# Expert result rows: store moved from ordered block DMAs on the sync queue to per-row indirect scatters on the GpSimd queue

A Trainium2 kernel in raw Bass, reviewed for correctness before it was run.

## The reference

~~~python
import math
import jax, jax.numpy as jnp
from jax import lax
import numpy as np
D_MODEL = 1024
BATCH = 1
SEQ = 512
DEPTH = 1
CHUNK = 64
QBLOCK = 128
A_HEADS = 8
A_HEAD_DIM = 64
A_WIDTH = A_HEADS * A_HEAD_DIM
KV_RANK = 128
IDX_HEADS = 8
IDX_DIM = 64
IDX_TOPK_MAX = 256
IDX_W_SCALE = (IDX_HEADS ** -0.5) * (IDX_DIM ** -0.5)
ATTN_SCALE = A_HEAD_DIM ** -0.5
NUM_BUCKETS = 32
MAX_DISTANCE = 128
B_HEADS = 4
B_KEY_DIM = 128
B_VAL_DIM = 128
B_WIDTH = B_HEADS * B_VAL_DIM
B_FDIM = B_HEADS * B_KEY_DIM
COL_AQ = A_WIDTH
COL_CKV = KV_RANK
COL_IQ = IDX_HEADS * IDX_DIM
COL_IK = IDX_DIM
COL_IW = IDX_HEADS
COL_HQ = B_FDIM
COL_HF = B_FDIM
COL_HI = B_WIDTH
COL_HG = B_WIDTH
IN_WIDTH = COL_AQ + COL_CKV + COL_IQ + COL_IK + COL_IW + COL_HQ + COL_HF + COL_HI + COL_HG
SPLIT_POINTS = (
    COL_AQ,
    COL_AQ + COL_CKV,
    COL_AQ + COL_CKV + COL_IQ,
    COL_AQ + COL_CKV + COL_IQ + COL_IK,
    COL_AQ + COL_CKV + COL_IQ + COL_IK + COL_IW,
    COL_AQ + COL_CKV + COL_IQ + COL_IK + COL_IW + COL_HQ,
    COL_AQ + COL_CKV + COL_IQ + COL_IK + COL_IW + COL_HQ + COL_HF,
    COL_AQ + COL_CKV + COL_IQ + COL_IK + COL_IW + COL_HQ + COL_HF + COL_HI,
)
N_EXPERTS = 64
TOP_K = 8
N_GROUPS = 8
TOPK_GROUPS = 4
EXPERT_DIM = 256
SHARED_DIM = 256
ROUTED_SCALE = 2.5
MOE_BLOCK = 512
DEEPNORM_ALPHA = (2 * DEPTH) ** 0.25
DEEPNORM_BETA = (8 * DEPTH) ** -0.25
kernel_name = "hybrid_dsa_hgrn2_moe_deepnorm_adaln"
def _layernorm(x, g, b, eps=1e-5):
    xf = x.astype(jnp.float32)
    mu = jnp.mean(xf, -1, keepdims=True)
    var = jnp.mean(jnp.square(xf - mu), -1, keepdims=True)
    return ((xf - mu) * lax.rsqrt(var + eps) * g + b).astype(x.dtype)
def _rmsnorm(x, g, eps=1e-6):
    xf = x.astype(jnp.float32)
    return (xf * lax.rsqrt(jnp.mean(xf * xf, -1, keepdims=True) + eps) * g).astype(x.dtype)
def _t5_bucket(rel):
    nb = NUM_BUCKETS // 2
    max_exact = nb // 2
    ret = jnp.where(rel > 0, nb, 0)
    n = jnp.abs(rel)
    nf = jnp.maximum(n, 1).astype(jnp.float32)
    large = max_exact + (jnp.log(nf / max_exact) / math.log(MAX_DISTANCE / max_exact)
                         * (nb - max_exact)).astype(jnp.int32)
    large = jnp.minimum(large, nb - 1)
    return ret + jnp.where(n < max_exact, n, large)
def _dsa_attention(q, c_kv, iq, ik, iw, w_uk, w_uv, rel_bias):
    B, S = q.shape[0], q.shape[1]
    n_blk = S // QBLOCK
    k_sel = min(IDX_TOPK_MAX, S // 4)
    q_lat = jnp.einsum('bshd,hdr->bshr', q, w_uk)
    key_pos = jnp.arange(S, dtype=jnp.int32)
    def blocks(a):
        return a.reshape((B, n_blk, QBLOCK) + a.shape[2:]).swapaxes(0, 1)
    def one_block(args):
        j, qb, iqb, iwb = args
        q_pos = j * QBLOCK + jnp.arange(QBLOCK, dtype=jnp.int32)
        limit = (q_pos // CHUNK + 1) * CHUNK
        rel = jax.nn.relu(jnp.einsum('bthd,bsd->bths', iqb, ik))
        idx_score = jnp.einsum('bth,bths->bts', iwb, rel).astype(jnp.float32)
        admissible = key_pos[None, :] < limit[:, None]
        idx_score = jnp.where(admissible[None], idx_score, -jnp.inf)
        _, sel = lax.top_k(idx_score, k_sel)
        valid = sel < limit[None, :, None]
        c_sel = jax.vmap(lambda cc, ii: cc[ii])(c_kv, sel)
        bias = rel_bias[_t5_bucket(sel - q_pos[None, :, None])]
        logits = (jnp.einsum('bthr,btkr->bthk', qb, c_sel).astype(jnp.float32) * ATTN_SCALE
                  + jnp.transpose(bias, (0, 1, 3, 2)).astype(jnp.float32))
        logits = jnp.where(valid[:, :, None, :], logits, -jnp.inf)
        p = jax.nn.softmax(logits, axis=-1).astype(c_sel.dtype)
        o_lat = jnp.einsum('bthk,btkr->bthr', p, c_sel)
        return jnp.einsum('bthr,hre->bthe', o_lat, w_uv).reshape(B, QBLOCK, A_WIDTH)
    out = lax.map(one_block, (jnp.arange(n_blk, dtype=jnp.int32), blocks(q_lat), blocks(iq), blocks(iw)))
    return out.swapaxes(0, 1).reshape(B, S, A_WIDTH)
def _chunked_gla(q, k, v, logf):
    B, S, H, DK = q.shape
    DV = v.shape[-1]
    n = S // CHUNK
    def to_chunks(a):
        return a.reshape(B, n, CHUNK, H, a.shape[-1]).transpose(1, 0, 3, 2, 4)
    causal = jnp.tril(jnp.ones((CHUNK, CHUNK), dtype=bool))
    def step(state, inp):
        qc, kc, vc, gc = inp
        b = jnp.cumsum(gc, axis=2)
        diff = b[:, :, :, None, :] - b[:, :, None, :, :]
        decay = jnp.exp(jnp.where(causal[:, :, None], diff, -jnp.inf))
        att = jnp.einsum('bhtd,bhsd,bhtsd->bhts', qc, kc, decay)
        o = jnp.einsum('bhts,bhsv->bhtv', att, vc) + jnp.einsum('bhtd,bhdv->bhtv', qc * jnp.exp(b), state)
        b_last = b[:, :, -1:, :]
        state = (jnp.exp(b_last[:, :, 0, :])[..., None] * state
                 + jnp.einsum('bhsd,bhsv->bhdv', kc * jnp.exp(b_last - b), vc))
        return state, o
    state0 = jnp.zeros((B, H, DK, DV), jnp.float32)
    _, o = lax.scan(step, state0, (to_chunks(q), to_chunks(k), to_chunks(v), to_chunks(logf)))
    return o.transpose(1, 0, 3, 2, 4).reshape(B, S, H, DV)
def _hgrn2(hq, hf, hi, hg, lb, gnorm_g):
    B, S = hq.shape[0], hq.shape[1]
    q = jax.nn.silu(hq.astype(jnp.float32)).reshape(B, S, B_HEADS, B_KEY_DIM)
    zf = hf.astype(jnp.float32)
    logf = jnp.logaddexp(jnp.log(lb), jnp.log1p(-lb) + jax.nn.log_sigmoid(zf))
    k = (1.0 - jnp.exp(logf)).reshape(B, S, B_HEADS, B_KEY_DIM)
    logf = logf.reshape(B, S, B_HEADS, B_KEY_DIM)
    v = hi.astype(jnp.float32).reshape(B, S, B_HEADS, B_VAL_DIM)
    o = _chunked_gla(q, k, v, logf)
    o = _rmsnorm(o, gnorm_g) * jax.nn.silu(hg.astype(jnp.float32)).reshape(B, S, B_HEADS, B_VAL_DIM)
    return o.reshape(B, S, B_WIDTH).astype(hq.dtype)
def _moe(u, w_router, router_bias, w_gate, w_up, w_down, ws_gate, ws_up, ws_down):
    B, S, D = u.shape
    T = B * S
    t = u.reshape(T, D)
    scores = jax.nn.sigmoid((t @ w_router).astype(jnp.float32))
    sel_scores = scores + router_bias.astype(jnp.float32)
    grp = sel_scores.reshape(T, N_GROUPS, N_EXPERTS // N_GROUPS)
    grp_score = jnp.sum(lax.top_k(grp, 2)[0], axis=-1)
    _, top_g = lax.top_k(grp_score, TOPK_GROUPS)
    g_mask = jnp.any(top_g[..., None] == jnp.arange(N_GROUPS)[None, None, :], axis=1)
    e_mask = jnp.repeat(g_mask, N_EXPERTS // N_GROUPS, axis=1)
    _, top_e = lax.top_k(jnp.where(e_mask, sel_scores, -jnp.inf), TOP_K)
    w = jnp.take_along_axis(scores, top_e, axis=1)
    w = w / jnp.sum(w, -1, keepdims=True) * ROUTED_SCALE
    gates = jnp.zeros((T, N_EXPERTS), jnp.float32).at[jnp.arange(T)[:, None], top_e].set(w)
    n_blk = -(-T // MOE_BLOCK)
    pad = n_blk * MOE_BLOCK - T
    tp = jnp.pad(t, ((0, pad), (0, 0))).reshape(n_blk, MOE_BLOCK, D)
    gp = jnp.pad(gates, ((0, pad), (0, 0))).reshape(n_blk, MOE_BLOCK, N_EXPERTS).astype(t.dtype)
    def expert_block(args):
        xb, gb = args
        h = jax.nn.silu(jnp.einsum('td,edf->tef', xb, w_gate)) * jnp.einsum('td,edf->tef', xb, w_up)
        return jnp.einsum('tef,efd->td', h * gb[:, :, None], w_down)
    routed = lax.map(expert_block, (tp, gp)).reshape(n_blk * MOE_BLOCK, D)[:T]
    shared = (jax.nn.silu(t @ ws_gate) * (t @ ws_up)) @ ws_down
    return (routed + shared).reshape(B, S, D)
def setup_inputs(seed: int = 0) -> dict:
    key = jax.random.key(seed)
    ks = jax.random.split(key, 26)
    L, D = DEPTH, D_MODEL
    nrm = jax.random.normal
    f32 = jnp.float32
    return {
        "x": nrm(ks[0], (BATCH, SEQ, D), f32),
        "c": nrm(ks[1], (BATCH, D), f32),
        "w_ada": nrm(ks[2], (L, D, 6 * D), f32) * (0.1 * D ** -0.5),
        "b_ada": nrm(ks[3], (L, 6 * D), f32) * 0.02,
        "w_in": nrm(ks[4], (L, D, IN_WIDTH), f32) * D ** -0.5,
        "kv_norm_g": 1.0 + 0.02 * nrm(ks[5], (L, KV_RANK), f32),
        "w_uk": nrm(ks[6], (L, A_HEADS, A_HEAD_DIM, KV_RANK), f32) * KV_RANK ** -0.5,
        "w_uv": nrm(ks[7], (L, A_HEADS, KV_RANK, A_HEAD_DIM), f32) * (DEEPNORM_BETA * KV_RANK ** -0.5),
        "rel_bias": nrm(ks[8], (NUM_BUCKETS, A_HEADS), f32) * 0.5,
        "hgrn_lb": nrm(ks[9], (L, B_FDIM), f32),
        "gnorm_g": 1.0 + 0.02 * nrm(ks[10], (L, B_VAL_DIM), f32),
        "w_out": nrm(ks[11], (L, D, D), f32) * (DEEPNORM_BETA * D ** -0.5),
        "ln1_g": 1.0 + 0.02 * nrm(ks[12], (L, D), f32),
        "ln1_b": 0.02 * nrm(ks[13], (L, D), f32),
        "w_router": nrm(ks[14], (L, D, N_EXPERTS), f32) * D ** -0.5,
        "router_bias": 0.01 * nrm(ks[15], (L, N_EXPERTS), f32),
        "w_gate": nrm(ks[16], (L, N_EXPERTS, D, EXPERT_DIM), f32) * D ** -0.5,
        "w_up": nrm(ks[17], (L, N_EXPERTS, D, EXPERT_DIM), f32) * D ** -0.5,
        "w_down": nrm(ks[18], (L, N_EXPERTS, EXPERT_DIM, D), f32) * (DEEPNORM_BETA * EXPERT_DIM ** -0.5),
        "ws_gate": nrm(ks[19], (L, D, SHARED_DIM), f32) * D ** -0.5,
        "ws_up": nrm(ks[20], (L, D, SHARED_DIM), f32) * D ** -0.5,
        "ws_down": nrm(ks[21], (L, SHARED_DIM, D), f32) * (DEEPNORM_BETA * SHARED_DIM ** -0.5),
        "ln2_g": 1.0 + 0.02 * nrm(ks[22], (L, D), f32),
        "ln2_b": 0.02 * nrm(ks[23], (L, D), f32),
    }
def reference(x, c, w_ada, b_ada, w_in, kv_norm_g, w_uk, w_uv, rel_bias, hgrn_lb, gnorm_g, w_out,
              ln1_g, ln1_b, w_router, router_bias, w_gate, w_up, w_down, ws_gate, ws_up, ws_down,
              ln2_g, ln2_b):
    B, S, D = x.shape
    lbs = jnp.cumsum(jax.nn.softmax(hgrn_lb.astype(jnp.float32), axis=0), axis=0)
    lbs = jnp.clip(lbs - lbs[0:1], 0.0, 1.0 - 1e-6)
    cond = jax.nn.silu(c)
    for l in range(DEPTH):
        mod = cond @ w_ada[l] + b_ada[l]
        sh1, sc1, g1, sh2, sc2, g2 = jnp.split(mod, 6, axis=-1)
        u = x * (1.0 + sc1[:, None]) + sh1[:, None]
        z = u @ w_in[l]
        aq, ckv, iq, ik, iw, hq, hf, hi, hg = jnp.split(z, SPLIT_POINTS, axis=-1)
        ya = _dsa_attention(
            aq.reshape(B, S, A_HEADS, A_HEAD_DIM),
            _rmsnorm(ckv, kv_norm_g[l]),
            iq.reshape(B, S, IDX_HEADS, IDX_DIM),
            ik,
            iw * IDX_W_SCALE,
            w_uk[l], w_uv[l], rel_bias)
        yb = _hgrn2(hq, hf, hi, hg, lbs[l], gnorm_g[l])
        y = jnp.concatenate([ya, yb], axis=-1) @ w_out[l]
        x = _layernorm(DEEPNORM_ALPHA * x + (1.0 + g1[:, None]) * y, ln1_g[l], ln1_b[l])
        u = x * (1.0 + sc2[:, None]) + sh2[:, None]
        y = _moe(u, w_router[l], router_bias[l], w_gate[l], w_up[l], w_down[l],
                 ws_gate[l], ws_up[l], ws_down[l])
        x = _layernorm(DEEPNORM_ALPHA * x + (1.0 + g2[:, None]) * y, ln2_g[l], ln2_b[l])
    return x
_drawn_inputs = setup_inputs
def setup_inputs(seed=0):
    import zlib
    import numpy as np
    out = dict(_drawn_inputs(seed))
    spreads = {}
    factors = {'kv_norm_g': 5.013, 'gnorm_g': 2.901, 'ln2_g': 2.823, 'ln2_b': 2.909}
    for name, (base, spread) in spreads.items():
        noise = np.random.default_rng([zlib.crc32(name.encode()), seed]).standard_normal(out[name].shape)
        drawn = base * np.exp(spread * noise) if base else spread * noise
        out[name] = __import__('jax').numpy.asarray(drawn.astype(out[name].dtype))
    for name, factor in factors.items():
        out[name] = (out[name] * factor).astype(out[name].dtype)
    return out
~~~

## The kernel before

This version passed the check below.

Parts that the change does not touch are left out, as marked.

~~~python
from contextlib import ExitStack
import concourse.bass as bass
import numpy as np
from concourse import mybir
F32 = mybir.dt.float32
BF16 = mybir.dt.bfloat16
F32R = mybir.dt.float32r
I32 = mybir.dt.int32
ALU = mybir.AluOpType
ACT = mybir.ActivationFunctionType
AX_X = mybir.AxisListType.X
P = 128
T, D = 512, 1024
NT = T // P
KD = D // P
HA, DA, R = 8, 64, 128
TOPK = 128
HB, DK = 4, 128
NE, ED, NG, TG, EK = 64, 256, 8, 4, 8
KF = ED // P
ALPHA = 2.0 ** 0.25
ATTN_SCALE = DA ** -0.5
IDX_SCALE = (8 ** -0.5) * (64 ** -0.5)
ROUTED_SCALE = 2.5
NEG = -1.0e30
FILL = -3.0e38
TAKEN = -3.4e38
RING = 4
W = 512
NBIAS = 640
LEVELS = [64, 32, 16, 8, 4, 2, 1]
MAXPASS = NT
UNROLL = 4
J3 = 4
OOB = 4096
# ... lines 36 to 52 left out
def build(nc, x, c, w_ada, b_ada, w_in, kv_norm_g, w_uk, w_uv, rel_bias, hgrn_lb, gnorm_g, w_out,
# ... lines 54 to 64 left out
    mods_d = nc.dram_tensor("mod_rows", (8, W), F32).ap()
    vbias_d = nc.dram_tensor("bias_by_position", (HA, P, NBIAS), F32).ap()
    u2_d = nc.dram_tensor("u2_rows", (T, D), F32).ap()
    y_d = nc.dram_tensor("expert_rows", (T * EK + P, D), F32).ap()
    with ExitStack() as ctx:
        def sb(name, shape, dt=F32, at=ctx):
            return at.enter_context(nc.sbuf_tensor(name, shape, dt))
        def sem(name):
            return ctx.enter_context(nc.semaphore(name))
        ps = [ctx.enter_context(nc.psum_tensor(f"ps{i}", [P, 512], F32)) for i in range(8)]
# ... lines 75 to 140 left out
        PT = big1[:].rearrange("p a (h n) -> p a h n", n=P)
# ... lines 142 to 173 left out
        SHARED = 1
# ... lines 175 to 276 left out
        ROWS, ROWS_EARLY = 8, 6
# ... lines 278 to 285 left out
        NSTEP = NT * HA + 4
        X_BANK = [0, 4, 5, 6, 1, 2, 3, 4]
        QL_ORDER = [4, 5, 6, 7, 3, 0, 1, 2]
        r_read = sem("r_read")
        u2_ready = sem("u2_ready")
        def normalise(dve, step, r, dst, t):
# ... lines 292 to 297 left out
            step.wait()
            dve.tensor_scalar(stat[:, 32:33], stat[:, 17:18], 1e-5, None, ALU.add).then_inc(r_ready, 1)
            dve.wait_ge(r_std, t + 1)
            step(dve.reciprocal(stat[:, 34:35], stat[:, 33:34]))
# ... lines 302 to 304 left out
        NB = UNROLL * 6
        ON_DVE = 2
        ON_PE = EK - ON_DVE
        DIAGS = 12
# ... lines 309 to 314 left out
        tri8_ready = sem("tri8_ready")
        gu_done = sem("gu_done")
        silu_ready = sem("silu_ready")
        h_ready = sem("h_ready")
# ... lines 319 to 323 left out
        y2_done = sem("y2_done")
        y2_left = sem("y2_left")
        y2_right = sem("y2_right")
        x1_scaled = sem("x1_scaled")
        sum_scaled = sem("sum_scaled")
        sum_ready = sem("sum_ready")
        hot_ready = sem("hot_ready")
        idx_done = sem("idx_done")
        low_ready = sem("low_ready")
        idx_ready = sem("idx_ready")
        xg_zero = sem("xg_zero")
        gathered = [sem(f"gathered{i}") for i in range(2)]
        xt2_done = sem("xt2_done")
        xt2_act = sem("xt2_act")
        xt2_dve = sem("xt2_dve")
        w_full = [sem(f"w_full{i}") for i in range(UNROLL)]
        gu_full = [sem(f"gu_full{i}") for i in range(UNROLL)]
        xt_raw_ready = sem("xt_raw_ready")
        gu_hi_ready = sem("gu_hi_ready")
        gu_lo_ready = sem("gu_lo_ready")
        y_stored = sem("y_stored")
        yg_loaded = [sem(f"yg_loaded{i}") for i in range(NB // 2)]
        yg_added = sem("yg_added")
        yg_summed = sem("yg_summed")
        diag_ready = sem("diag_ready")
        tile_taken = sem("tile_taken")
        scale_ready = sem("scale_ready")
        normed = sem("normed")
        row_out = sem("row_out")
        last_out = sem("last_out")
        out_stored = sem("out_stored")
        tri8 = sb("tri8", [P, 64])
        cnt = sb("cnt", [P, MAXPASS, NE])
        base = sb("base", [P, MAXPASS, NE])
        grow = sb("grow", [P, MAXPASS * NE])
        base_i = sb("base_i", [1, MAXPASS * NE], I32)
        yg = wx[:].rearrange("p a b d -> p (a b) d")
        diag = xT
        def pair_loaded(eng, m):
            eng.wait_ge(yg_loaded[m % NB // 2], 32 * (m // NB + 1))
        wg_v = w_gate[0].rearrange("e (p j) n -> e p (j n)", j=KD)
        wu_v = w_up[0].rearrange("e (p j) n -> e p (j n)", j=KD)
        wd_v = w_down[0].rearrange("e (p j) n -> e p (j n)", j=KF)
        VIRT = NT
        def slot_weights(s):
            w = wx[:, s, :, :].rearrange("p a n -> p (a n)")
            return (w[:, 0:2048].rearrange("p (j n) -> p j n", j=KD), w[:, 2048:4096].rearrange("p (j n) -> p j n", j=KD),
                    w[:, 4096:6144].rearrange("p (j n) -> p j n", j=KF))
        def gate_up_weights(s):
            return wx[:, s, 0:4, :].rearrange("p a n -> p (a n)").rearrange("p (k j n) -> p k j n", k=2, j=KD)
        def flat_weights(s):
            w = wx[:, s, :, :].rearrange("p a n -> p (a n)")
            return w[:, 0:2048], w[:, 2048:4096], w[:, 4096:6144]
        def steps(eng):
            eng.wait_ge(route_ready, 1)
            more = eng.value_load(nit[0:1, 0:1], min_val=0, max_val=(MAXPASS - 1) * NE)
            return eng.snap(more + NE)
        def sync_tail(sp):
            sp.wait_ge(rows_used, ROWS)
# ... lines 383 to 385 left out
            def load(s, e, parts=range(3)):
                for k in parts:
                    dst, src = flat_weights(s)[k], (wg_v, wu_v, wd_v)[k]
                    sp.dma_start(dst, src[e] if isinstance(e, int) else src[bass.ds(e, 1)].rearrange("o p n -> (o p) n"))\
                        .then_inc(w_full[s] if k == 2 else gu_full[s], 16)
            for t in range(NT):
                if t == NT - 1:
                    sp.wait_ge(wo_done, NT)
                    load(0, 0)
                sp.wait_ge(u2_ready, t + 1)
                sp.dma_start(u2_d[t * P:(t + 1) * P, :], u2[:, t % 2, :]).then_inc(u2_stored[t % 2], 16)
            sp.wait_ge(x1_ready, NT)
            load(2, 2, (0, 1))
            load(3, 3, (1, 2))
            sp.wait_ge(gu_done, VIRT)
            for b_ in range(2):
                sp.wait_ge(gathered[b_], 16)
            load(1, 1, (0, 1))
            load(2, 2, (2,))
            load(3, 3, (0,))
            sp.wait_ge(y2_done, VIRT)
            load(1, 1, (2,))
            n_steps = steps(sp)
            def store(u, row, waits, stored):
                sp.wait_ge(y_stored, stored)
                sp.wait_ge(y2_left, waits)
                sp.wait_ge(y2_right, waits)
                sp.dma_start(y_d[bass.ds(row, P), :], yb_[:, u % 2, :]).then_inc(y_stored, 16)
            def first_row(col):
                return sp.value_load(base_i[0:1, bass.ds(col, 1)], min_val=0, max_val=T * EK)
            n16 = sp.snap(n_steps * 16)
            with sp.Fori(0, n_steps - UNROLL, UNROLL) as i:
                i16 = sp.snap(i * 16)
                for u in range(UNROLL):
                    done = sp.snap(i + (VIRT + u + 1))
                    stored = sp.snap(i16 + (u + 4) * 16)
                    row = first_row(i + u)
                    e = sp.snap((i + (UNROLL + u)) % NE)
                    sp.wait_ge(gu_done, done)
                    load(u, e, (0, 1))
                    sp.wait_ge(y2_done, done)
                    load(u, e, (2,))
                    store(u, row, done, stored)
            for u in range(UNROLL):
                done = sp.snap(n_steps + (VIRT + u + 1 - UNROLL))
                row = first_row(n_steps + (u - UNROLL))
                stored = n16 + u * 16
                done = sp.snap(sp.to_reg(done), min_val=1, max_val=1024)
                store(u, row, done, stored)
            sp.dma_start(lnrow[:, 0, :], ln2_g[0:1, :].broadcast_to([P, D])).then_inc(ln_loaded, 16)
            sp.dma_start(lnrow[:, 1, :], ln2_b[0:1, :].broadcast_to([P, D])).then_inc(ln_loaded, 16)
            for t in range(NT):
                if t < NT - 1:
                    sp.wait_ge(row_out, t + 1)
                else:
                    sp.wait_ge(last_out, 1)
                sp.dma_start(out_t[:, t, :], x1[:, t, :]).then_inc(out_stored, 16)
            sp.wait_ge(out_stored, 16 * NT)
        def pool_tail(pool):
            pool.wait_ge(u2t_done, 2 * NT)
            pool.memset(tri8[:], 1.0).then_inc(tri8_ready, 1)
            pool.wait_ge(tri8_ready, 1)
            v = tri8[:].rearrange("p (a b) -> p a b", b=NG)
            pool.affine_select(out=v, in_=v, compare_op=ALU.is_gt, fill=0.0, base=0, pattern=[[1, NG], [-1, NG]],
                               channel_multiplier=0).then_inc(tri8_ready, 1)
            pool.memset(xg[:, 0, :], 0.0).then_inc(xg_zero, 1)
            pool.memset(xg[:, 1, :], 0.0).then_inc(xg_zero, 1)
            pool.memset(posr[:, :, MAXPASS * NE:], -1.0e6).then_inc(xg_zero, 1)
            pool.memset(yb_[:, 0, 0:1], 0.0).then_inc(y_stored, 32)
            pool.memset(yb_[:, 1, 0:1], 0.0).then_inc(y_stored, 32)
            for t in range(2):
                pool.wait_ge(u2_stored[t], 32)
            pool.wait_ge(xg_zero, 3)
            def gather(col, buf, bound=T - 1):
                pool.indirect_dma_start(out=xg[:, buf, :], out_offset=None, in_=u2_d[:, :],
                                        in_offset=bass.IndirectOffsetOnAxis(ap=idx[:, col:col + 1], axis=0),
                                        bounds_check=bound, oob_is_err=False).then_inc(gathered[buf], 16)
            for k in range(2):
                pool.wait_ge(idx_ready, k + 1)
                gather(k, k)
            n_steps = steps(pool)
            last, zero = pool.alloc_register("last_row"), pool.alloc_register("row_zero")
            pool.reg_mov(zero, 0)
            def expert(i, u):
                pool.wait_ge(idx_ready, i + (u + 3))
                pool.reg_add(last, zero, T - 1)
                gather((u + 2) % 4, u % 2, last)
            for u in range(UNROLL):
                expert(0, u)
                pool.wait_ge(y2_left, VIRT)
                pool.wait_ge(y2_right, VIRT)
                pool.wait_ge(x1_scaled, u + 1)
                pool.tensor_tensor(acc[:, u, :], acc[:, u, :], mods[:, 3, :], ALU.mult).then_inc(sum_scaled, 1)
                pool.wait_ge(sum_scaled, u + 1)
                pool.tensor_tensor(acc[:, u, :], acc[:, u, :], x1[:, u, :], ALU.add).then_inc(sum_ready, 1)
            with pool.Fori(UNROLL, n_steps, UNROLL) as i:
                for u in range(UNROLL):
                    expert(i, u)
            pool.wait_ge(y_stored, 16 * n_steps + 64)
            for b_ in range(2):
                pool.wait_ge(gathered[b_], 8 * n_steps + 16)
            for s in range(UNROLL):
                pool.wait_ge(w_full[s], 4 * n_steps)
                pool.wait_ge(gu_full[s], 8 * n_steps)
            pool.reg_add(last, zero, T * EK - 1)
            for m in range(NT * EK):
                if m >= NB:
                    t, k = (m - NB) // EK, (m - NB) % EK
                    if k < ON_DVE:
                        pool.wait_ge(yg_added, t + 1)
                    else:
                        pool.wait_ge(yg_summed, ON_PE * t + (k - ON_DVE) // 2 * 2 + 2)
                pool.indirect_dma_start(out=yg[:, m % NB, :], out_offset=None, in_=y_d[0:T * EK, :],
                                        in_offset=bass.IndirectOffsetOnAxis(ap=slot8i[:, m:m + 1], axis=0),
                                        bounds_check=last, oob_is_err=False).then_inc(yg_loaded[m % NB // 2], 16)
        def act_tail(act):
            def weights_high(s):
                act.activation(wd_hi[:], flat_weights(s)[2], ACT.Copy).then_inc(wd_hi_ready, 1)
            def gate_up_high(s, loaded, used):
                act.wait_ge(gu_full[s], loaded)
                if used is not None:
                    act.wait_ge(gu_done, used)
                act.activation(gu_hi[:], gate_up_weights(s)[:, :, 0:J3, :], ACT.Copy).then_inc(gu_hi_ready, 1)
            def rows_high(n):
# ... lines 510 to 513 left out
            def silu_gate(n, u):
                act.wait_ge(gu_done, n + 1)
                if not isinstance(n, int) or n >= 2:
                    act.wait_ge(ht_done, n - 1)
                act.activation(hs[:, u % 2, :], ps[u % 2][:, 0:ED], ACT.Silu).then_inc(silu_ready, 1)
            def turned(n, u):
                act.wait_ge(ht_done, n + 1)
                if not isinstance(n, int) or n >= 2:
                    act.wait_ge(y2_done, n - 1)
                act.activation(hT_hi[:, u % 2, :, :], ps[4][:, 0:ED].rearrange("p (j n) -> p j n", n=P),
                               ACT.Copy).then_inc(ht_ready, 1)
            def shared_out(t):
                act.wait_ge(y2_done, t + 1)
                act.wait_ge(u2_stored[0], 32)
                act.wait_ge(u2_stored[1], 32)
                act.activation(acc[:, t, 0:512], ps[6][:], ACT.Copy).then_inc(y2_left, 1)
                act.activation(acc[:, t, 512:1024], ps[7][:], ACT.Copy).then_inc(y2_right, 1)
            silu_gate(0, 0)
            silu_gate(1, 1)
# ... lines 533 to 536 left out
            act.wait_ge(x1_ready, NT)
            gate_up_high(0, 32, None)
            silu_gate(2, 2)
            silu_gate(3, 3)
# ... lines 541 to 546 left out
            def expert(i, u, more=True):
                first = isinstance(i, int)
                if not first or u >= 1:
                    act.wait_ge(y2_done, i + (VIRT + u - 1))
                    act.wait_ge(w_full[(u - 1) % UNROLL], 4 * i + (16 if u >= 1 else 0))
                    weights_high((u - 1) % UNROLL)
                    turned(i + (VIRT + u - 1), u - 1)
                silu_gate(i + (VIRT + u), u)
                rows_high(i + (u + 1))
                if more:
                    gate_up_high((u + 1) % UNROLL, 8 * i + (32 if u < UNROLL - 1 else 64), i + (VIRT + u + 1))
            for u in range(UNROLL):
                expert(0, u)
                act.activation(x1[:, u, :], x1[:, u, :], ACT.Copy, scale=ALPHA).then_inc(x1_scaled, 1)
            with act.Fori(UNROLL, n_steps - UNROLL, UNROLL) as i:
                for u in range(UNROLL):
                    expert(i, u)
            tail = act.snap(act.to_reg(n_steps - UNROLL), min_val=NE - UNROLL, max_val=MAXPASS * NE)
            for u in range(UNROLL):
                expert(tail, u, u < UNROLL - 1)
            act.wait_ge(y2_done, n_steps + (VIRT - 1))
            act.wait_ge(w_full[UNROLL - 1], 4 * n_steps)
            weights_high(UNROLL - 1)
            turned(n_steps + (VIRT - 1), UNROLL - 1)
            def diagonals(t):
                for d in range(ON_PE * t, ON_PE * (t + 1)):
                    if d >= DIAGS:
                        act.wait_ge(yg_summed, d - DIAGS + 1)
                    g = t * EK + ON_DVE + d % ON_PE
                    act.activation(diag[:, d % DIAGS, :], ident[:], ACT.Copy, scale=gate8[:, g:g + 1]).then_inc(diag_ready, 1)
            act.wait_ge(gu_done, n_steps + VIRT)
            act.wait_ge(xt2_dve, n_steps + 1)
            act.wait_ge(xt2_act, n_steps + 1)
# ... lines 580 to 591 left out
        def pe_tail(pe, turn_u2, router):
            def gate_up(n, u, s, lhs):
                if not isinstance(n, int) or n >= 2:
                    pe.wait_ge(h_ready, n - 1)
                for k, w in enumerate(slot_weights(s)[0:2]):
                    for j in range(KD):
                        mm = pe.matmul(ps[u % 2][:, k * ED:(k + 1) * ED], lhs(j), w[:, j, :],
                                       start=(j == 0), stop=(j == KD - 1))
                mm.then_inc(gu_done, 1)
            def gate_up_split(n, u):
                pe.wait_ge(h_ready, n - 1)
                pe.wait_ge(gu_full[u], n * 8 + (32 - 8 * (VIRT + u)))
                raw = gate_up_weights(u)
                bank = ps[u % 2][:].rearrange("p (k n) -> p k n", n=ED)
                for j in range(J3, KD):
                    pe.matmul(bank, xT_raw[:, j - J3, :], raw[:, :, j, :], start=(j == J3), stop=False)
                pe.wait_ge(xt2_dve, n - VIRT + 1)
                pe.wait_ge(gu_lo_ready, n - VIRT + 1)
                for j in range(J3):
                    for k, (a, w) in enumerate(((xT_hi, gu_hi), (xT_hi, gu_lo[u]), (xT_lo, gu_hi))):
                        mm = pe.matmul(bank, a[:, j, :], w[:, :, j, :], start=False, stop=(j == J3 - 1 and k == 2))
                mm.then_inc(gu_done, 1)
            def turn_h(n, u):
                pe.wait_ge(h_ready, n + 1)
                if not isinstance(n, int) or n >= 1:
                    pe.wait_ge(ht_lo_ready, n)
                for j in range(KF):
                    mm = pe.transpose(ps[4][:, j * P:(j + 1) * P], hs[:, u % 2, j::KF], ident[:])
                mm.then_inc(ht_done, 1)
            def down(n, u, s, weights):
                pe.wait_ge(ht_lo_ready, n + 1)
                pe.wait_ge(wd_ready, weights)
                if not isinstance(n, int) or n >= 1:
                    pe.wait_ge(y2_left, n)
                    pe.wait_ge(y2_right, n)
                hi, lo = (w[:].rearrange("p (j n) -> p j n", j=KF) for w in (wd_hi, wd_lo[s]))
                passes = [(a, w, j) for j in range(KF) for a, w in ((hT_hi, hi), (hT_hi, lo), (hT_lo, hi))]
# ... lines 629 to 633 left out
            def places():
                pe.wait_ge(mask_ready, 1)
                for t in range(NT):
                    for q in range(t):
                        pe.matmul(ps[2][:, t * NE:(t + 1) * NE], onesb[:], maskb[:, q, :], start=(q == 0), stop=False)
                    pe.matmul(ps[2][:, t * NE:(t + 1) * NE], trib[:], maskb[:, t, :], start=(t == 0), stop=True)
                for t in range(NT):
                    mm = pe.matmul(ps[3][:, 0:NE], onesb[:], maskb[:, t, :], start=(t == 0), stop=(t == NT - 1))
                mm.then_inc(pos_done, 1)
            def tokens_of(n, k):
                pe.wait_ge(hot_ready, n + 1)
                if not isinstance(n, int) or n >= 1:
                    pe.wait_ge(idx_ready, n)
                for t in range(NT):
                    mm = pe.matmul(ps[5][:, 0:2], sel1[:, k % 2, t, :], tok[:, t, :], start=(t == 0), stop=(t == NT - 1))
                mm.then_inc(idx_done, 1)
            def turn_rows(buf):
# ... lines 651 to 653 left out
                mm.then_inc(xt2_done, 1)
            def shared_gate_up(t, first=0, last=2 * KD):
                if first == 0 and t >= 2:
                    pe.wait_ge(h_ready, t - 1)
# ... lines 658 to 661 left out
                if last == 2 * KD:
                    mm.then_inc(gu_done, 1)
            pe.wait_ge(shared_loaded, 48)
            turn_u2(NT - 1)
# ... lines 666 to 714 left out
        def dve_tail(dve, step):
            sc, sel, gs, m_, tmp, tmp2 = (rt[:, k, :] for k in range(6))
            G = NT * NG
# ... lines 718 to 744 left out
            dve.wait_ge(tri8_ready, 2)
            seq(dve.tensor_scalar(sc, sc, 1.0, None, ALU.add))
            seq(dve.reciprocal(sc, sc))
            seq(dve.tensor_tensor(sel.rearrange("p (t e) -> p t e", e=NE), sc.rearrange("p (t e) -> p t e", e=NE),
# ... lines 749 to 763 left out
            seq(dve.tensor_reduce(gs[:, G:2 * G], tmp.rearrange("p (g h) -> p g h", h=NG), AX_X, ALU.add))
            seq(dve.tensor_scalar(gs[:, 2 * G:3 * G], gs[:, G:2 * G], float(TG), None, ALU.is_lt))
            seq(dve.tensor_scalar(gs[:, 3 * G:4 * G], gs[:, 2 * G:3 * G], -1.0, -FILL, ALU.add, ALU.mult))
            grouped = lambda a: a.rearrange("p (g e) -> p g e", e=8)
# ... lines 768 to 774 left out
            step.wait()
            seq(dve.tensor_scalar(m_, sel, TAKEN, None, ALU.is_equal))
            dve.tensor_copy(maskb[:].rearrange("p t e -> p (t e)"), m_).then_inc(mask_ready, 1)
            turned_low(0, 0)
            gate_times_up(1, 1)
            gf, ak = gates[:].rearrange("p t e -> p (t e)"), akey[:].rearrange("p t e -> p (t e)")
            flat = lambda a: a[:].rearrange("p r e -> p (r e)")
            e_rows = lambda a: a.unsqueeze(1).broadcast_to([P, NT, NE])
            by_e = lambda a: a.rearrange("p (t e) -> p t e", e=NE)
            SHIFT = 1.0e6
            def shifted_places():
                dve.wait_ge(pos_done, 1)
                dve.wait_ge(xg_zero, 3)
                seq(dve.scalar_tensor_tensor(out=tmp2, in0=m_, scalar=SHIFT, in1=ps[2][:, 0:NT * NE], op0=ALU.mult, op1=ALU.add))
                seq(dve.tensor_scalar(posr[:, :, 0:NE], by_e(tmp2), -SHIFT, None, ALU.add))
            def counts():
                for r in range(MAXPASS):
                    step(dve.tensor_scalar(cnt[:, r, :], ps[3][:, 0:NE], float(-P * r), 0.0, ALU.add, ALU.max))
                seq(dve.tensor_reduce(grp[0:1, 40:41], ps[3][0:1, 0:NE], AX_X, ALU.max))
            def passes():
                for r in range(1, MAXPASS):
                    step(dve.tensor_scalar(posr[:, :, r * NE:(r + 1) * NE], by_e(tmp2), -SHIFT - P * r, None, ALU.add))
                seq(dve.tensor_scalar(cnt[:], cnt[:], float(P), None, ALU.min))
                seq(dve.tensor_copy(grow[:], ones[:, 0:1].broadcast_to([P, MAXPASS * NE])))
                seq(dve.tensor_tensor_scan(flat(base), grow[:], flat(cnt), 0.0, ALU.mult, ALU.add))
                seq(dve.tensor_tensor(flat(base), flat(base), flat(cnt), ALU.subtract))
                seq(dve.tensor_copy(base_i[:], base[0:1].rearrange("p r e -> p (r e)")))
                seq(dve.tensor_scalar(grp[0:1, 41:42], grp[0:1, 40:41], float(P), None, ALU.is_gt))
                for k in (2, 3):
                    seq(dve.tensor_scalar(grp[0:1, 42:43], grp[0:1, 40:41], float(k * P), None, ALU.is_gt))
                    seq(dve.tensor_tensor(grp[0:1, 41:42], grp[0:1, 41:42], grp[0:1, 42:43], ALU.add))
                dve.tensor_scalar(nit[0:1, 0:1], grp[0:1, 41:42], float(NE), None, ALU.mult).then_inc(route_ready, 1)
            def gate_values():
                seq(dve.tensor_tensor(gf, sc, m_, ALU.mult))
                seq(dve.tensor_reduce(grp[:, 32:36], gates[:], AX_X, ALU.add))
                seq(dve.reciprocal(grp[:, 36:40], grp[:, 32:36]))
                seq(dve.scalar_tensor_tensor(out=gates[:], in0=gates[:], scalar=ROUTED_SCALE,
                                             in1=grp[:, 36:40].unsqueeze(2).broadcast_to([P, NT, NE]), op0=ALU.mult, op1=ALU.mult))
            def slot_keys():
                seq(dve.scalar_tensor_tensor(out=by_e(tmp), in0=by_e(tmp2), scalar=1.0 - SHIFT, in1=e_rows(base[:, 0, :]),
                                             op0=ALU.add, op1=ALU.add))
                for r in range(1, MAXPASS):
                    seq(dve.tensor_tensor(cnt[:, 0, :], base[:, r, :], base[:, r - 1, :], ALU.subtract))
                    seq(dve.tensor_scalar(cnt[:, 0, :], cnt[:, 0, :], float(-P), None, ALU.add))
                    seq(dve.scalar_tensor_tensor(out=by_e(sel), in0=by_e(tmp2), scalar=SHIFT + P * r,
                                                 in1=e_rows(cnt[:, 0, :]), op0=ALU.is_ge, op1=ALU.mult))
                    seq(dve.tensor_tensor(tmp, tmp, sel, ALU.add))
                seq(dve.tensor_tensor(ak, tmp, m_, ALU.mult))
            def output_slots(tiles):
                for t in tiles:
                    seq(dve.max(slot8[:, t, :], akey[:, t, :]))
                    seq(dve.tensor_scalar(slot8i[:, t * EK:(t + 1) * EK], slot8[:, t, :], -1.0, None, ALU.add))
                    hit = rt[:, 4:6, :].rearrange("p a n -> p (a n)").rearrange("p (k e) -> p k e", e=NE)
                    seq(dve.tensor_tensor(hit, akey[:, t, :].unsqueeze(1).broadcast_to([P, EK, NE]),
                                          slot8[:, t, :].unsqueeze(2).broadcast_to([P, EK, NE]), ALU.is_equal))
                    seq(dve.tensor_tensor(hit, hit, gates[:, t, :].unsqueeze(1).broadcast_to([P, EK, NE]), ALU.mult))
                    seq(dve.tensor_reduce(gate8[:, t * EK:(t + 1) * EK], hit, AX_X, ALU.add))
            def one_hots(n, col, k):
                if not isinstance(n, int) or n >= 2:
                    dve.wait_ge(idx_done, n - 1)
                dve.tensor_tensor(sel1[:, k % 2, :, :], slot_row[:].unsqueeze(1).broadcast_to([P, NT, P]),
                                  col.broadcast_to([P, NT, P]), ALU.is_equal).then_inc(hot_ready, 1)
            def indices(n, k):
                dve.wait_ge(idx_done, n + 1)
                dve.tensor_scalar(low[:, k % 2:k % 2 + 1], ps[5][:, 1:2], float(OOB), None, ALU.add).then_inc(low_ready, 1)
                dve.wait_ge(low_ready, n + 1)
                dve.tensor_tensor(idx[:, k % 4:k % 4 + 1], ps[5][:, 0:1], low[:, k % 2:k % 2 + 1], ALU.add).then_inc(idx_ready, 1)
# ... lines 842 to 846 left out
            turned_low(1, 1)
            indices(1, 1)
            one_hots(2, posr[:, :, 2:3], 0)
            gate_values()
            passes()
            gate_up_low(0, 0)
            gate_times_up(2, 2)
            slot_keys()
            gate_times_up(3, 3)
            turned_low(2, 2)
            rows_low(0)
            turned_low(3, 3)
            n_steps = steps(dve)
            def rows_out(i, u):
                dve.wait_ge(y2_done, i + (VIRT + u + 1))
                dve.wait_ge(y_stored, 16 * i + (16 * u + 48))
                dve.tensor_tensor(yb_[:, u % 2, 0:512], ps[6][:], mods[:, 3, 0:512], ALU.mult).then_inc(y2_left, 1)
                dve.tensor_tensor(yb_[:, u % 2, 512:1024], ps[7][:], mods[:, 3, 512:1024], ALU.mult).then_inc(y2_right, 1)
            def expert(i, u, more=True):
                indices(i + (u + 2), u + 2)
                col = slice(u + 3, u + 4) if isinstance(i, int) else bass.ds(i + (u + 3), 1)
                one_hots(i + (u + 3), posr[:, :, col], u + 1)
                if not isinstance(i, int) or u >= 1:
                    weights_low((u - 1) % UNROLL, i + (u + 1))
                    turned_low(i + (VIRT + u - 1), u - 1)
                gate_times_up(i + (VIRT + u), u)
                rows_low(i + (u + 1))
                if more:
                    gate_up_low((u + 1) % UNROLL, i + (u + 1))
                if not isinstance(i, int) or u >= 1:
                    rows_out(i, u - 1)
            for u in range(UNROLL):
                expert(0, u)
                output_slots((u,))
            with dve.Fori(UNROLL, n_steps - UNROLL, UNROLL) as i:
                for u in range(UNROLL):
                    expert(i, u)
            tail = dve.snap(dve.to_reg(n_steps - UNROLL), min_val=NE - UNROLL, max_val=MAXPASS * NE)
            for u in range(UNROLL):
                expert(tail, u, u < UNROLL - 1)
            weights_low(UNROLL - 1, n_steps + 1)
            turned_low(n_steps + (VIRT - 1), UNROLL - 1)
            rows_out(n_steps, -1)
            def scales(t):
                st = stat[:, 16 * t:16 * t + 16]
                dve.wait_ge(r_std, NT + t + 1)
                seq(dve.reciprocal(st[:, 14:15], st[:, 15:16]))
                dve.scalar_tensor_tensor(out=st[:, 13:14], in0=st[:, 12:13], scalar=-1.0, in1=st[:, 14:15],
                                         op0=ALU.mult, op1=ALU.mult).then_inc(scale_ready, 1)
            dve.wait_ge(sum_ready, NT)
            dve.wait_ge(ln_loaded, 64)
            for t in range(NT):
                r, st = acc[:, t, :], stat[:, 16 * t:16 * t + 16]
                for k in range(ON_DVE):
                    m = t * EK + k
                    pair_loaded(dve, m)
                    ins = dve.scalar_tensor_tensor(out=r, in0=yg[:, m % NB, :], scalar=gate8[:, m:m + 1], in1=r,
# ... lines 904 to 918 left out
                seq(dve.bn_aggr(st[:, 12:14], st[:, 0:12]))
                dve.tensor_scalar(st[:, 14:15], st[:, 13:14], 1e-5, None, ALU.add).then_inc(r_ready, 1)
                if t >= 1:
                    dve.wait_ge(normed, t)
# ... lines 923 to 931 left out
        def _(sp):
            def load_unit(n):
# ... lines 934 to 936 left out
                if kind == "ada":
                    slot = ring[:, n % RING, :, :].rearrange("p j n -> p (j n)").rearrange("p (j n) -> p j n", n=D)
                    for k, (col, j0, j1) in enumerate(parts):
                        sp.dma_start(slot[:, j0 % 4:j0 % 4 + j1 - j0, :], ada_v[:, j0:j1, col:col + D])\
                            .then_inc(ada_late if k else ring_full[n % RING], 16)
                    return
                src = {"z": win_v, "out": wout_v}[kind]
                for at, col, w in parts:
                    sp.dma_start(ring[:, n % RING, :, at:at + w], src[:, :, col:col + w]).then_inc(ring_full[n % RING], 16)
            def load_rows(k):
                sp.dma_start(row_buf[k], ada_v[:, 4 * (k % 2):4 * (k % 2) + 4, (2 + k // 2) * D:(3 + k // 2) * D])\
# ... lines 948 to 1007 left out
        NCONST = 8
        @block.scalar
        def _(act):
# ... lines 1011 to 1034 left out
            zc = [0]
            def evac(dst, func=ACT.Identity, src=None, scale=1.0):
                n = zc[0]
                act.wait_ge(z_done, n + 1)
                act.activation(dst, ps[n % 4][:] if src is None else src(ps[n % 4]), func, scale=scale).then_inc(z_evac, 1)
                zc[0] += 1
            for m in range(4):
# ... lines 1042 to 1101 left out
            def bias_band(h0, n):
                act.dma_start(biasT[:, h0:h0 + n, :],
                              bass.AP(tensor=vbias_d.tensor, offset=vbias_d.offset + h0 * P * NBIAS + P - 1,
                                      ap=[[NBIAS - 1, P], [P * NBIAS, n], [1, 512]])).then_inc(bias_loaded, 16)
            act.wait_ge(vb_stored, 16)
            act.wait_ge(qk_ready, len(LEVELS) + 2)
# ... lines 1108 to 1188 left out
        def _(pe):
# ... lines 1190 to 1207 left out
            def z_bank():
# ... lines 1209 to 1212 left out
                return ps[n % 4]
            def feature_tile(unit, col):
                bank = z_bank()
                for j in range(KD):
# ... lines 1217 to 1220 left out
                mm.then_inc(z_done, 1)
            def token_tile(unit, t, col, w):
                bank = z_bank()
                for j in range(KD):
# ... lines 1225 to 1350 left out
            for s in range(NSTEP):
                if s < NT * HA:
# ... lines 1353 to 1357 left out
                    pe.matmul(ps[s % 2][:, 0:w], identb[:], selb[:, block_cols[b]:block_cols[b] + w],
                              start=False, stop=True).then_inc(lg_done, 1)
                if 0 <= s - 1 < NT * HA:
                    n = s - 1
# ... lines 1362 to 1438 left out
        def _(dve):
            step = Steps(dve, v_seq)
            def ada_terms(w, j0, dst, used, late=False):
                for j in range(j0, j0 + 4):
                    if j == 0:
# ... lines 1444 to 1454 left out
            def ada_rows(k):
# ... lines 1456 to 1458 left out
                ada_terms(row_buf[k], 4 * (k % 2), big2[:, (2 + k // 2) % 4, :], rows_used)
            def last_row(i):
                j, h = i // 2, i % 2
                k = ROWS_EARLY + j // 4
# ... lines 1463 to 1495 left out
            step.wait()
            dve.tensor_scalar(small[:, 4:8], small[:, 0:4], 1e-6, None, ALU.add).then_inc(ckv_var, 1)
            n = 0
            for b in (3, 2, 1):
                w = P * (b + 1)
                sc = scores[:, b, 0:w]
                for h in range(8):
                    dve.wait_ge(rel_relu, n + 1)
                    if h == 0:
                        dve.tensor_scalar(sc, work[:, n % 2, 0:w], iw[:, b, 0:1], None, ALU.mult).then_inc(rel_used, 1)
                    else:
                        dve.wait_ge(rel_used, n)
# ... lines 1508 to 1683 left out
def kernel(**inputs):
# ... lines 1685 to 1692 left out
    for name in names:
        a = _np.ascontiguousarray(inputs[name])
        arrays[f"in_{name}"] = a
        args.append(nc.dram_tensor(f"in_{name}", a.shape, mybir.dt.from_np(a.dtype), kind="ExternalInput").ap())
    out = nc.dram_tensor("out_0", (1, T, D), F32, kind="ExternalOutput").ap()
# ... lines 1698 to 1702 left out
~~~

## The change

Each expert step used to write a full 128-row block of results to `y_d` from the sync queue, one store after another, so that the next block could overwrite the unused rows. The new version computes a destination row for every partition in `row_of` and pushes unused rows past the bounds check. GpSimd then scatters only the real rows by indirect DMA. Since valid rows never overlap, the stores need no chain between them, and the sync queue is left to stream weights.

~~~diff
--- before.py
+++ after.py
@@ -341,8 +341,9 @@
         xt_raw_ready = sem("xt_raw_ready")
         gu_hi_ready = sem("gu_hi_ready")
         gu_lo_ready = sem("gu_lo_ready")
         y_stored = sem("y_stored")
+        rowi_ready = sem("rowi_ready")
         yg_loaded = [sem(f"yg_loaded{i}") for i in range(NB // 2)]
         yg_added = sem("yg_added")
         yg_summed = sem("yg_summed")
         diag_ready = sem("diag_ready")
@@ -355,9 +356,11 @@
         tri8 = sb("tri8", [P, 64])
         cnt = sb("cnt", [P, MAXPASS, NE])
         base = sb("base", [P, MAXPASS, NE])
         grow = sb("grow", [P, MAXPASS * NE])
-        base_i = sb("base_i", [1, MAXPASS * NE], I32)
+        pcol = sb("pcol", [P, 1])
+        row_of = sb("row_of", [P, MAXPASS * NE], I32)
+        rowi = sb("rowi", [P, 2], I32)
         yg = wx[:].rearrange("p a b d -> p (a b) d")
         diag = xT
         def pair_loaded(eng, m):
             eng.wait_ge(yg_loaded[m % NB // 2], 32 * (m // NB + 1))
@@ -405,34 +408,18 @@
             load(3, 3, (0,))
             sp.wait_ge(y2_done, VIRT)
             load(1, 1, (2,))
             n_steps = steps(sp)
-            def store(u, row, waits, stored):
-                sp.wait_ge(y_stored, stored)
-                sp.wait_ge(y2_left, waits)
-                sp.wait_ge(y2_right, waits)
-                sp.dma_start(y_d[bass.ds(row, P), :], yb_[:, u % 2, :]).then_inc(y_stored, 16)
-            def first_row(col):
-                return sp.value_load(base_i[0:1, bass.ds(col, 1)], min_val=0, max_val=T * EK)
-            n16 = sp.snap(n_steps * 16)
             with sp.Fori(0, n_steps - UNROLL, UNROLL) as i:
-                i16 = sp.snap(i * 16)
                 for u in range(UNROLL):
                     done = sp.snap(i + (VIRT + u + 1))
-                    stored = sp.snap(i16 + (u + 4) * 16)
-                    row = first_row(i + u)
                     e = sp.snap((i + (UNROLL + u)) % NE)
                     sp.wait_ge(gu_done, done)
                     load(u, e, (0, 1))
                     sp.wait_ge(y2_done, done)
                     load(u, e, (2,))
-                    store(u, row, done, stored)
-            for u in range(UNROLL):
-                done = sp.snap(n_steps + (VIRT + u + 1 - UNROLL))
-                row = first_row(n_steps + (u - UNROLL))
-                stored = n16 + u * 16
-                done = sp.snap(sp.to_reg(done), min_val=1, max_val=1024)
-                store(u, row, done, stored)
+            last = sp.snap(n_steps + VIRT)
+            sp.wait_ge(gu_done, last)
             sp.dma_start(lnrow[:, 0, :], ln2_g[0:1, :].broadcast_to([P, D])).then_inc(ln_loaded, 16)
             sp.dma_start(lnrow[:, 1, :], ln2_b[0:1, :].broadcast_to([P, D])).then_inc(ln_loaded, 16)
             for t in range(NT):
                 if t < NT - 1:
@@ -450,10 +437,8 @@
                                channel_multiplier=0).then_inc(tri8_ready, 1)
             pool.memset(xg[:, 0, :], 0.0).then_inc(xg_zero, 1)
             pool.memset(xg[:, 1, :], 0.0).then_inc(xg_zero, 1)
             pool.memset(posr[:, :, MAXPASS * NE:], -1.0e6).then_inc(xg_zero, 1)
-            pool.memset(yb_[:, 0, 0:1], 0.0).then_inc(y_stored, 32)
-            pool.memset(yb_[:, 1, 0:1], 0.0).then_inc(y_stored, 32)
             for t in range(2):
                 pool.wait_ge(u2_stored[t], 32)
             pool.wait_ge(xg_zero, 3)
             def gather(col, buf, bound=T - 1):
@@ -465,12 +450,23 @@
                 gather(k, k)
             n_steps = steps(pool)
             last, zero = pool.alloc_register("last_row"), pool.alloc_register("row_zero")
             pool.reg_mov(zero, 0)
+            def put_rows(n, u):
+                pool.wait_ge(y2_left, n + (VIRT + 1))
+                pool.wait_ge(y2_right, n + (VIRT + 1))
+                pool.wait_ge(rowi_ready, n + 1)
+                pool.reg_add(last_row, zero, T * EK - 1)
+                pool.indirect_dma_start(out=y_d[0:T * EK, :], out_offset=bass.IndirectOffsetOnAxis(ap=rowi[:, u % 2:u % 2 + 1], axis=0),
+                                        in_=yb_[:, u % 2, :], in_offset=None, bounds_check=last_row,
+                                        oob_is_err=False).then_inc(y_stored, 16)
+            last_row = pool.alloc_register("last_result_row")
             def expert(i, u):
                 pool.wait_ge(idx_ready, i + (u + 3))
                 pool.reg_add(last, zero, T - 1)
                 gather((u + 2) % 4, u % 2, last)
+                if not isinstance(i, int) or u >= 2:
+                    put_rows(i + (u - 2), u)
             for u in range(UNROLL):
                 expert(0, u)
                 pool.wait_ge(y2_left, VIRT)
                 pool.wait_ge(y2_right, VIRT)
@@ -480,9 +476,11 @@
                 pool.tensor_tensor(acc[:, u, :], acc[:, u, :], x1[:, u, :], ALU.add).then_inc(sum_ready, 1)
             with pool.Fori(UNROLL, n_steps, UNROLL) as i:
                 for u in range(UNROLL):
                     expert(i, u)
-            pool.wait_ge(y_stored, 16 * n_steps + 64)
+            put_rows(n_steps - 2, 0)
+            put_rows(n_steps - 1, 1)
+            pool.wait_ge(y_stored, 16 * n_steps)
             for b_ in range(2):
                 pool.wait_ge(gathered[b_], 8 * n_steps + 16)
             for s in range(UNROLL):
                 pool.wait_ge(w_full[s], 4 * n_steps)
@@ -560,9 +558,9 @@
                 act.activation(x1[:, u, :], x1[:, u, :], ACT.Copy, scale=ALPHA).then_inc(x1_scaled, 1)
             with act.Fori(UNROLL, n_steps - UNROLL, UNROLL) as i:
                 for u in range(UNROLL):
                     expert(i, u)
-            tail = act.snap(act.to_reg(n_steps - UNROLL), min_val=NE - UNROLL, max_val=MAXPASS * NE)
+            tail = act.snap(act.to_reg(n_steps - UNROLL), min_val=NE - UNROLL, max_val=MAXPASS * NE - UNROLL)
             for u in range(UNROLL):
                 expert(tail, u, u < UNROLL - 1)
             act.wait_ge(y2_done, n_steps + (VIRT - 1))
             act.wait_ge(w_full[UNROLL - 1], 4 * n_steps)
@@ -797,9 +795,11 @@
                 seq(dve.tensor_scalar(cnt[:], cnt[:], float(P), None, ALU.min))
                 seq(dve.tensor_copy(grow[:], ones[:, 0:1].broadcast_to([P, MAXPASS * NE])))
                 seq(dve.tensor_tensor_scan(flat(base), grow[:], flat(cnt), 0.0, ALU.mult, ALU.add))
                 seq(dve.tensor_tensor(flat(base), flat(base), flat(cnt), ALU.subtract))
-                seq(dve.tensor_copy(base_i[:], base[0:1].rearrange("p r e -> p (r e)")))
+                seq(dve.tensor_copy(pcol[:], tok[:, 0, 1:2]))
+                seq(dve.tensor_scalar(grow[:], flat(cnt), pcol[:], float(2 * T * EK), ALU.is_le, ALU.mult))
+                seq(dve.scalar_tensor_tensor(out=row_of[:], in0=flat(base), scalar=pcol[:], in1=grow[:], op0=ALU.add, op1=ALU.add))
                 seq(dve.tensor_scalar(grp[0:1, 41:42], grp[0:1, 40:41], float(P), None, ALU.is_gt))
                 for k in (2, 3):
                     seq(dve.tensor_scalar(grp[0:1, 42:43], grp[0:1, 40:41], float(k * P), None, ALU.is_gt))
                     seq(dve.tensor_tensor(grp[0:1, 41:42], grp[0:1, 41:42], grp[0:1, 42:43], ALU.add))
@@ -858,9 +858,12 @@
             turned_low(3, 3)
             n_steps = steps(dve)
             def rows_out(i, u):
                 dve.wait_ge(y2_done, i + (VIRT + u + 1))
-                dve.wait_ge(y_stored, 16 * i + (16 * u + 48))
+                if not isinstance(i, int) or u >= 2:
+                    dve.wait_ge(y_stored, 16 * i + 16 * (u - 1))
+                col = slice(u, u + 1) if isinstance(i, int) else bass.ds(i + u, 1)
+                dve.tensor_copy(rowi[:, u % 2:u % 2 + 1], row_of[:, col]).then_inc(rowi_ready, 1)
                 dve.tensor_tensor(yb_[:, u % 2, 0:512], ps[6][:], mods[:, 3, 0:512], ALU.mult).then_inc(y2_left, 1)
                 dve.tensor_tensor(yb_[:, u % 2, 512:1024], ps[7][:], mods[:, 3, 512:1024], ALU.mult).then_inc(y2_right, 1)
             def expert(i, u, more=True):
                 indices(i + (u + 2), u + 2)
@@ -880,9 +883,9 @@
                 output_slots((u,))
             with dve.Fori(UNROLL, n_steps - UNROLL, UNROLL) as i:
                 for u in range(UNROLL):
                     expert(i, u)
-            tail = dve.snap(dve.to_reg(n_steps - UNROLL), min_val=NE - UNROLL, max_val=MAXPASS * NE)
+            tail = dve.snap(dve.to_reg(n_steps - UNROLL), min_val=NE - UNROLL, max_val=MAXPASS * NE - UNROLL)
             for u in range(UNROLL):
                 expert(tail, u, u < UNROLL - 1)
             weights_low(UNROLL - 1, n_steps + 1)
             turned_low(n_steps + (VIRT - 1), UNROLL - 1)
~~~

## The check

The check is the build for the chip, then a run in the instruction-level simulator with its race detector on. The run must end, and the outputs must be finite and agree with the reference within bounds. The ways it can end:

A. it passes
B. a data race: two accesses to the same memory (SBUF, PSUM or DRAM) that nothing orders, a PSUM bank conflict among them
C. a semaphore race: a wait that different increments can meet, or an increment or clear that is not ordered with a wait and can change what the wait sees
D. deadlock or hang: instructions wait on each other for ever, whether the build finds the cycle, the simulator stops, or the run times out
E. NaN or inf turns up in an output or on the way
F. wrong values: finite, but they differ from the reference by more than the check allows
G. a read of memory that was never written or still holds another tile's data, or an access out of bounds
H. the build refuses the kernel: no space, an operand or instruction that the hardware rules do not allow, or a check of the builder such as low-precision accumulation
I. the chip stops the program with an error

## The review, before the run

**Store semaphore (least trusted).** `put_rows` increments `y_stored` by 16 and never waits on it. Its waits are `y2_left`, `y2_right` and `rowi_ready`, plus `idx_ready` in the enclosing `expert`. The old `store` began with `sp.wait_ge(y_stored, stored)`, which kept one store in flight.

DVE reuses `yb_` and `rowi` behind `dve.wait_ge(y_stored, 16 * i + 16 * (u - 1))`. For step n that is 16(n-1), meant to say that stores 0..n-2 have finished.

- Take n = 2, so the wait is for 16. Store 0 is issued in GpSimd `expert(0, 2)`. Store 1 is issued in `expert(0, 3)`, once `idx_ready` reaches 6 and rows 1 are written.
- DVE `expert(0, 3)` raises `idx_ready` to 6 in `indices` at its start and reaches `rows_out(0, 2)` only at its end. Rows 1 were written one expert earlier, with no `y_stored` wait.
- Stores 0 and 1 can therefore both be in flight at that wait, and either one's 16 increments meet it.
- The same holds in steady state. At rows n, stores n-2 and n-1 are both open, and DVE's previous wait covers only stores up to n-3.

The Trainium skill's DMA page says that two DMAs in flight on one semaphore can satisfy a count before the earlier one lands, and that sharing a queue does not order completion. If store n-1 fills the count, DVE overwrites `yb_[:, u % 2, :]` and `rowi[:, u % 2]` while store n-2 still reads them.

The rest of the kernel avoids this pattern. `u2_stored[t % 2]`, `gathered[buf]`, `gu_full[s]` and `yg_loaded[m % NB // 2]` are split by buffer, or waited on only for a full total. Two `y_stored` semaphores by parity would close the gap.

**Writes to `y_d`.** Two scatters can be open on `y_d[0:T * EK, :]`. The valid rows are disjoint, because `base` is an exclusive prefix sum and only p < cnt stays in bounds. A detector that takes the whole output pattern as the footprint would call this a data race. The later gathers are safe: `pool.wait_ge(y_stored, 16 * n_steps)` needs every increment from all n_steps stores.

**Row values.** `grow` becomes 8192 where cnt <= p, so an unused row is at least 8192, above the bound of 4095. Valid rows are base + p <= 4095, and all 4096 get written. Values stay below 2^24, so the conversion to I32 is exact. `tok[:, 0, 1:2]` must hold the partition number. Its construction is hidden, but the `low` arithmetic in `indices` fits that reading. `passes()` runs before `slot_keys()` overwrites `cnt`, and each step there that leads to `row_of` sits in `seq`.

**Counts.** `rowi_ready` rises once per `rows_out`, and step n waits for n+1. `y2_left` and `y2_right` get VIRT increments from ACT and then one per step, so n+VIRT+1 is right. GpSimd issues n_steps-2 stores in its experts plus two at the end.

**Deadlock.** `put_rows(n)` sits in GpSimd expert n+2. The `idx_ready` wait there already comes after DVE's `rows_out(n)` in expert n+1. The `x1_scaled` waits in the prologue depend on ACT experts that do not need the blocked DVE rows. No cycle was found.

**Bounds.** The `tail` maximum is now 252, so `row_of` is read up to column 254 there. `rows_out(n_steps, -1)` reads at most column 255 of 256. Parity with u = -1 gives slot 1, which is correct.

**Initialisation.** Both halves of `yb_` and one column of `rowi` are written before each store. The removed memsets only primed the semaphore.

**Tail reuse.** GpSimd's final waits still cover every weight load and, through `y2_left`, every down projection before `yg` overwrites `wx`. `lnrow` reloads after the last `gu_done`, which is safe unless it aliases something hidden.

**Space.** `row_of` costs the same per-partition bytes as `base_i`. `pcol`, `rowi` and one semaphore are small additions.

Chances: A 0.22, B 0.13, C 0.53, D 0.02, E 0.01, F 0.04, G 0.02, H 0.02, I 0.01.

Forecast: C.

## The result

The version failed with a semaphore race.

~~~text
SemaphoreRace: DVE (I-4406) waits for semaphore $231 y_stored >= 16, which can be met by Pool (I-288) (incremented it to 16) and also by Pool (I-302) (incremented it to 32): on hardware the wait may pass after either.
~~~

## The repair

A later version passed the same check. Against the failing version:

~~~diff
--- before.py
+++ after.py
@@ -335,19 +335,19 @@
         gathered = [sem(f"gathered{i}") for i in range(2)]
         xt2_done = sem("xt2_done")
         xt2_act = sem("xt2_act")
         xt2_dve = sem("xt2_dve")
         w_full = [sem(f"w_full{i}") for i in range(UNROLL)]
         gu_full = [sem(f"gu_full{i}") for i in range(UNROLL)]
         xt_raw_ready = sem("xt_raw_ready")
         gu_hi_ready = sem("gu_hi_ready")
         gu_lo_ready = sem("gu_lo_ready")
-        y_stored = sem("y_stored")
+        y_stored = [sem(f"y_stored{i}") for i in range(2)]
         rowi_ready = sem("rowi_ready")
         yg_loaded = [sem(f"yg_loaded{i}") for i in range(NB // 2)]
         yg_added = sem("yg_added")
         yg_summed = sem("yg_summed")
         diag_ready = sem("diag_ready")
         tile_taken = sem("tile_taken")
         scale_ready = sem("scale_ready")
         normed = sem("normed")
         row_out = sem("row_out")
@@ -452,19 +452,19 @@
             last, zero = pool.alloc_register("last_row"), pool.alloc_register("row_zero")
             pool.reg_mov(zero, 0)
             def put_rows(n, u):
                 pool.wait_ge(y2_left, n + (VIRT + 1))
                 pool.wait_ge(y2_right, n + (VIRT + 1))
                 pool.wait_ge(rowi_ready, n + 1)
                 pool.reg_add(last_row, zero, T * EK - 1)
                 pool.indirect_dma_start(out=y_d[0:T * EK, :], out_offset=bass.IndirectOffsetOnAxis(ap=rowi[:, u % 2:u % 2 + 1], axis=0),
                                         in_=yb_[:, u % 2, :], in_offset=None, bounds_check=last_row,
-                                        oob_is_err=False).then_inc(y_stored, 16)
+                                        oob_is_err=False).then_inc(y_stored[u % 2], 16)
             last_row = pool.alloc_register("last_result_row")
             def expert(i, u):
                 pool.wait_ge(idx_ready, i + (u + 3))
                 pool.reg_add(last, zero, T - 1)
                 gather((u + 2) % 4, u % 2, last)
                 if not isinstance(i, int) or u >= 2:
                     put_rows(i + (u - 2), u)
             for u in range(UNROLL):
                 expert(0, u)
@@ -473,19 +473,20 @@
                 pool.wait_ge(x1_scaled, u + 1)
                 pool.tensor_tensor(acc[:, u, :], acc[:, u, :], mods[:, 3, :], ALU.mult).then_inc(sum_scaled, 1)
                 pool.wait_ge(sum_scaled, u + 1)
                 pool.tensor_tensor(acc[:, u, :], acc[:, u, :], x1[:, u, :], ALU.add).then_inc(sum_ready, 1)
             with pool.Fori(UNROLL, n_steps, UNROLL) as i:
                 for u in range(UNROLL):
                     expert(i, u)
             put_rows(n_steps - 2, 0)
             put_rows(n_steps - 1, 1)
-            pool.wait_ge(y_stored, 16 * n_steps)
+            for b_ in range(2):
+                pool.wait_ge(y_stored[b_], 8 * n_steps)
             for b_ in range(2):
                 pool.wait_ge(gathered[b_], 8 * n_steps + 16)
             for s in range(UNROLL):
                 pool.wait_ge(w_full[s], 4 * n_steps)
                 pool.wait_ge(gu_full[s], 8 * n_steps)
             pool.reg_add(last, zero, T * EK - 1)
             for m in range(NT * EK):
                 if m >= NB:
                     t, k = (m - NB) // EK, (m - NB) % EK
@@ -854,19 +855,19 @@
             slot_keys()
             gate_times_up(3, 3)
             turned_low(2, 2)
             rows_low(0)
             turned_low(3, 3)
             n_steps = steps(dve)
             def rows_out(i, u):
                 dve.wait_ge(y2_done, i + (VIRT + u + 1))
                 if not isinstance(i, int) or u >= 2:
-                    dve.wait_ge(y_stored, 16 * i + 16 * (u - 1))
+                    dve.wait_ge(y_stored[u % 2], 8 * i + 16 * (u // 2))
                 col = slice(u, u + 1) if isinstance(i, int) else bass.ds(i + u, 1)
                 dve.tensor_copy(rowi[:, u % 2:u % 2 + 1], row_of[:, col]).then_inc(rowi_ready, 1)
                 dve.tensor_tensor(yb_[:, u % 2, 0:512], ps[6][:], mods[:, 3, 0:512], ALU.mult).then_inc(y2_left, 1)
                 dve.tensor_tensor(yb_[:, u % 2, 512:1024], ps[7][:], mods[:, 3, 512:1024], ALU.mult).then_inc(y2_right, 1)
             def expert(i, u, more=True):
                 indices(i + (u + 2), u + 2)
                 col = slice(u + 3, u + 4) if isinstance(i, int) else bass.ds(i + (u + 3), 1)
                 one_hots(i + (u + 3), posr[:, :, col], u + 1)
                 if not isinstance(i, int) or u >= 1:
~~~

## Why

The fault is a single semaphore shared by two stores that can be open together, with a wait for a partial count. `put_rows` ends in `.then_inc(y_stored, 16)` and waits on `y2_left`, `y2_right` and `rowi_ready`, never on `y_stored`. On the other side `rows_out` waits with `dve.wait_ge(y_stored, 16 * i + 16 * (u - 1))` before it overwrites `rowi` and `yb_`.

The message's value of 16 identifies the wait. With `i` = 0 the wait is skipped for `u` below 2. `rows_out(0, 2)` gives 0 + 16 · 1 = 16. The next call, `rows_out(4, -1)`, already gives 64 − 32 = 32. So I-4406 is the wait in `rows_out(0, 2)`, at the end of DVE `expert(0, 3)`.

The first two stores are counted the same way. GpSimd's `expert(0, 0)` and `expert(0, 1)` issue none. `expert(0, 2)` calls `put_rows(0, 2)`, which takes the semaphore to 16 (I-288). `expert(0, 3)` calls `put_rows(1, 3)`, which takes it to 32 (I-302).

Nothing holds the second store behind the DVE wait. GpSimd `expert(0, 3)` needs `idx_ready` at 6, and DVE raises it in `indices` at the start of its own `expert(0, 3)`. `put_rows(1, 3)` needs `y2_left` and `y2_right` at VIRT + 2 and `rowi_ready` at 2. All three come from `rows_out(0, 1)`, which ran in DVE `expert(0, 2)` without a `y_stored` wait. Both stores may therefore be in flight when DVE waits for 16. Increments of store 1 can help to meet a wait that is meant to say store 0 has finished.

The earlier version was safe because `store` began with `sp.wait_ge(y_stored, stored)`, where `stored` was 64 + 16n for store n. That chain allowed one open store. The change removed the chain and kept the single counter.

The repair makes `y_stored` a list of two and increments `y_stored[u % 2]`. DVE now waits with `dve.wait_ge(y_stored[u % 2], 8 * i + 16 * (u // 2))`. For step n = i + u this is 16 times the number of earlier stores of the same parity. For `u` = −1 it is 8i − 16, which also fits, since the odd stores before i − 1 number i/2 − 1.

Store n of that parity is issued only after `rows_out` of step n has raised `y2_left`, `y2_right` and `rowi_ready`, and that comes after the wait. So each wait asks that every same-parity store issued so far be complete, and no later store of that parity can be open. This is a cure: the count now names exactly the store that last read the buffer.

The final loop `pool.wait_ge(y_stored[b_], 8 * n_steps)` follows from the split. The old `pool.wait_ge(y_stored, 16 * n_steps)` asked for the full total and was not ambiguous. The repair has no unrelated lines.

The repaired version can still have two scatters of different parity open on `y_d[0:T * EK, :]`, and it passed. That overlap was therefore not a failure of this check.

The message reports one wait. By the code, later waits for 16(n − 1) can have the two stores n − 2 and n − 1 open, but no message shows them.

## On a chip

Yes, it could do harm: the Trainium skill's DMA page says that two transfers in flight on one semaphore can fill a count before the earlier one has landed, and records stale data read that way on trn2. Here DVE could overwrite `yb_[:, 0, :]` while store 0 still reads it, so wrong rows could reach `y_d` with no error. This rests on that page and on the code; no chip run of this kernel is shown, and whether `rowi` is still being read at that moment is not settled.

## The review in hindsight

The review was right, and it named the very wait in the message. The deciding step was to put numbers on n = 2: "DVE `expert(0, 3)` raises `idx_ready` to 6 in `indices` at its start and reaches `rows_out(0, 2)` only at its end." That shows store 1 can be issued before the wait for 16 is met. Reading `put_rows` for its missing `y_stored` wait, and setting it beside the removed `sp.wait_ge(y_stored, stored)`, gave the cause. The remedy it proposed, two semaphores by parity, is the repair that passed.

Its second concern, two scatters open on `y_d`, belongs to the data-race ending, which was given 0.13. The repaired version keeps that overlap and passes, so the overlap did not fail this check; the run does not show why the detector accepted it. The remaining counts it gave, such as the `tail` maximum of 252 and the two closing `put_rows` calls, agree with the code.

## What to carry to other kernels

When a change removes a wait that kept DMAs on one semaphore in single file, look again at every other wait on that semaphore. A wait for a partial count of DMA increments shows that the earlier transfers have finished only if no later transfer's increments can arrive before all the counted ones have. For each such wait, write down which transfers can be open while it waits; if there are two or more and the count does not need all of them, one cure is to give each buffer its own semaphore, count only that buffer's transfers, and make the same check again for each new semaphore. A wait for the full total of all increments does not have this weakness.
